# Convolution, feed-forward and banded attention trunk for one 512-token sequence

A Trainium2 kernel in Tile, and a series of changes to it. Each change is traced through the code, then its result is given.

The kernel runs a gated depthwise-convolution block and a feed-forward block, then banded attention with sinks and a second feed-forward block, on a residual of eight `[128, 512]` tiles `h`. Weight chunks stream through four `raw` slots in the order of `PLAN`; `advance` splits most of them into `whi` and `wlo` for three-term matmuls, and chunks in `FULL` are used unsplit. The sequence is convolved in two halves of 256 tokens: `h0` runs beside the `pw1` projections, and `h1` runs as a background generator that `tick` advances between weight fetches. TensorE accumulates in eight PSUM banks, while VectorE, ScalarE and GpSimd evacuate, convolve and normalise. Dependencies follow the recorded accesses of each tile, and slot reuse waits for the last reader of the older tile.

## The inputs

The reference program's inputs, by name, type and shape:

~~~text
x: float32 [1, 512, 1024]
norm_mix: float32 [2, 1024]
norm_ffn: float32 [2, 1024]
conv_w_pw1: float32 [1, 1024, 2048]
conv_b_pw1: float32 [1, 2048]
conv_w_dw: float32 [1, 31, 1024]
conv_b_dw: float32 [1, 1024]
conv_ln_g: float32 [1, 1024]
conv_ln_b: float32 [1, 1024]
conv_w_pw2: float32 [1, 1024, 1024]
conv_b_pw2: float32 [1, 1024]
norm_kv: float32 [1024]
w_kv: float32 [1024, 512]
w_q: float32 [1, 1024, 1024]
w_o: float32 [1, 1024, 1024]
sinks: float32 [1, 16]
rel_bias: float32 [32, 16]
ffn_w_up: float32 [2, 1024, 5632]
ffn_w_down: float32 [2, 2816, 1024]
norm_final: float32 [1024]
~~~

## The kernel

This version passes the check below.

~~~python
from contextlib import ExitStack
import numpy as np
import concourse.bass as bass
import concourse.tile as tile
from concourse import mybir
from concourse.masks import make_identity
from concourse._compat import with_exitstack
F32 = mybir.dt.float32
F32R = mybir.dt.float32r
AF = mybir.ActivationFunctionType
ALU = mybir.AluOpType
PSUM = bass.MemoryType.PSUM
DRAM = bass.MemoryType.DRAM
P = 128
D = 1024
S = 512
FF = 2816
KT = D // P
FT = FF // P
TAPS = 31
PAD = TAPS - 1
NH = 16
HD = 64
NBLK = S // P
BAND = 2 * P
NBUCKET = 32
EPS = 1e-6
NEG = -1e30
HALVES0 = ((0, 8), (8, 11))
HALVES1 = ((0, 6), (6, 11))
CONV0 = ((0, 14, 17),) * 6 + ((0, 12, 19), (16, 0, 15))
FULL = {("pw1", ct) for ct in range(KT)}
CONV1 = ((0, 18, 13),) * 8
RATE = 2.3
DIAGS = 1
Q_HEADS = [g * 8 + s * 4 + j for g in range(2) for j in range(4) for s in range(2)]
HEAD_COLS = np.concatenate([np.arange(h * HD, (h + 1) * HD) for h in Q_HEADS])
PARAM_COLS = {}
_c = 0
for _n, _k in (("mix0", 8), ("mix1", 8), ("ffn0", 8), ("ffn1", 8), ("b1", 16), ("bdw", 8),
               ("lng", 8), ("lnb", 8), ("b2", 8), ("kv", 8), ("fin", 8)):
    PARAM_COLS[_n] = _c
    _c += _k
NPARAM = _c
def chunk_plan():
    plan = []
    def pw2():
        for g in range(2):
            for kp in range(KT // 2):
                plan.append(("pw2", kp, g))
    def ffn(layer, lo, hi):
        for pair in range(lo, hi):
            for half in range(2):
                for which in range(2):
                    plan.append(("up", layer, pair, half, which))
        for g in range(2):
            for kp in range(lo, hi):
                plan.append(("down", layer, kp, g))
    for ct in range(KT):
        plan.append(("pw1", ct))
        plan.append(("pw1", KT + ct))
    for _ in range(2):
        pw2()
        ffn(0, *HALVES0[0])
    ffn(0, *HALVES0[1])
    for part in range(2):
        for half in range(2):
            plan.append(("kv", part, half))
    for g in range(2):
        for kp in range(KT // 2):
            plan.append(("q", kp, g))
    for part in range(2):
        for g in range(2):
            for kp in range(2):
                plan.append(("o", part * 2 + kp, g))
    ffn(1, *HALVES1[0])
    ffn(1, *HALVES1[1])
    return plan
PLAN = chunk_plan()
CHUNKS = list(dict.fromkeys(PLAN))
CHUNK_AT = {c: i for i, c in enumerate(CHUNKS)}
def lay_weights(w):
    out = np.empty((len(CHUNKS), P, 1024), np.float32)
    q = w["w_q"][0][:, HEAD_COLS]
    o = w["w_o"][0][HEAD_COLS, :]
    for i, c in enumerate(CHUNKS):
        if c[0] == "pw1":
            t = w["conv_w_pw1"][0][:, c[1] * P:(c[1] + 1) * P].reshape(KT, P, P)
        elif c[0] in ("kv", "up"):
            if c[0] == "kv":
                src, half, col = w["w_kv"], c[2], c[1] * 256
            else:
                src, half, col = w["ffn_w_up"][c[1]], c[3], c[4] * FF + c[2] * 256
            t = src[half * 512:(half + 1) * 512, col:col + 256].reshape(4, P, 256)
        else:
            src = {"pw2": w["conv_w_pw2"][0], "q": q, "o": o}.get(c[0])
            if src is None:
                src = w["ffn_w_down"][c[1]]
            kp, g = c[-2], c[-1]
            t = src[kp * 256:(kp + 1) * 256, g * 512:(g + 1) * 512].reshape(2, P, 512)
        out[i].reshape(P, t.shape[0], t.shape[2])[...] = t.transpose(1, 0, 2)
    return out
def lay_params(w):
    vecs = {
        "mix0": w["norm_mix"][0], "mix1": w["norm_mix"][1],
        "ffn0": w["norm_ffn"][0], "ffn1": w["norm_ffn"][1],
        "b1": w["conv_b_pw1"][0], "bdw": w["conv_b_dw"][0],
        "lng": w["conv_ln_g"][0], "lnb": w["conv_ln_b"][0],
        "b2": w["conv_b_pw2"][0], "kv": w["norm_kv"], "fin": w["norm_final"],
    }
    return np.concatenate([vecs[n].reshape(-1, P) for n in PARAM_COLS]).T.copy()
def band_onehot():
    dist = np.arange(128)
    half = NBUCKET // 2
    ratio = np.log(np.maximum(dist, 1).astype(np.float32) / half) / np.float32(np.log(128 / half))
    large = np.minimum(half + (ratio * (NBUCKET - half)).astype(np.int32), NBUCKET - 1)
    bucket = np.where(dist < half, dist, large)
    t = np.zeros((NBUCKET + 1, 3 * P), np.float32)
    t[NBUCKET, :] = 1.0
    for j in range(128, 256):
        t[NBUCKET, j] = 0.0
        t[bucket[255 - j], j] = 1.0
    return t
@with_exitstack
def hybrid_trunk(ctx: ExitStack, tc: tile.TileContext, xT, W, prm_in, wdw_in, sinks, relb, onehot, outT):
    nc = tc.nc
    cpool = ctx.enter_context(tc.tile_pool(name="const", bufs=1))
    quads = ctx.enter_context(tc.tile_pool(name="quads", bufs=11))
    wpool = ctx.enter_context(tc.tile_pool(name="wts", bufs=3))
    tmp = ctx.enter_context(tc.tile_pool(name="tmp", bufs=5))
    small = ctx.enter_context(tc.tile_pool(name="small", bufs=4))
    ps = ctx.enter_context(tc.tile_pool(name="ps", bufs=8, space=PSUM))
    dpool = ctx.enter_context(tc.tile_pool(name="dram", bufs=1, space=DRAM))
    ctr = [0]
    def uid(s):
        ctr[0] += 1
        return f"{s}{ctr[0]}"
    def bank():
        return ps.tile([P, 512], F32, tag="bank", name=uid("bank"))
    def quad(dt=F32R):
        return quads.tile([P, 4, 512], dt, tag="quad", name=uid("quad"))
    def temp():
        return tmp.tile([P, 512], F32, tag="tmp", name=uid("tmp"))
    def f32(ap):
        return ap.bitcast(F32)
    stream = {"dma": 0, "split": 0, "use": 0}
    raws, splits = {}, {}
    DMA_AHEAD, SPLIT_AHEAD = 6, 2
    lo_engine = [nc.vector]
    def load(upto):
        while stream["dma"] < min(len(PLAN), upto):
            i = stream["dma"]
            r = wpool.tile([P, 1024], F32, tag="raw", name=uid("raw"), bufs=4)
            nc.sync.dma_start(r, W[CHUNK_AT[PLAN[i]]])
            raws[i] = r
            stream["dma"] += 1
    def advance():
        u = stream["use"]
        load(u + DMA_AHEAD)
        while stream["split"] < min(len(PLAN), u + SPLIT_AHEAD):
            i = stream["split"]
            r = raws.pop(i)
            stream["split"] += 1
            if PLAN[i] in FULL:
                splits[i] = (r, None)
                continue
            hi = wpool.tile([P, 1024], F32R, tag="whi", name=uid("whi"))
            lo = wpool.tile([P, 1024], F32R, tag="wlo", name=uid("wlo"))
            nc.scalar.copy(hi, r)
            lo_engine[0].tensor_sub(lo, r, f32(hi))
            splits[i] = (hi, lo)
    background = []
    rate = [0]
    def tick(n):
        while n > 0 and background:
            if next(background[0], "end") == "end":
                background.pop(0)
            else:
                n -= 1
    def flush():
        tick(1 << 30)
    due = [0.0]
    def get(*key):
        advance()
        due[0] += rate[0]
        tick(int(due[0]))
        due[0] -= int(due[0])
        i = stream["use"]
        assert PLAN[i] == key, (PLAN[i], key)
        stream["use"] += 1
        hi, lo = splits.pop(i)
        n = {"pw1": 8, "kv": 4, "up": 4}.get(key[0], 2)
        sh = dict(a=n)
        return tuple(w and w.rearrange("p (a b) -> p a b", **sh) for w in (hi, lo))
    def mm3(out, w, x, start, stop):
        nc.tensor.matmul(out, w[0], x[0], start=start, stop=False)
        nc.tensor.matmul(out, w[0], x[1], start=False, stop=False)
        nc.tensor.matmul(out, w[1], x[0], start=False, stop=stop)
    class Act:
        def __init__(self, n, w=512):
            self.per = 2048 // w
            self.q = [tuple(quads.tile([P, self.per, w], F32R, tag="quad", name=uid("quad")) for _ in range(2))
                      for _ in range(-(-n // self.per))]
        def __getitem__(self, i):
            a, b = self.q[i // self.per]
            return a[:, i % self.per, :], b[:, i % self.per, :]
    h = [cpool.tile([P, 512], F32, tag=f"h{i}", name=f"h{i}") for i in range(KT)]
    prm = cpool.tile([P, NPARAM], F32, tag="prm", name="prm")
    nc.sync.dma_start(prm, prm_in)
    nc.sync.dma_start(h[0], xT[0])
    load(1)
    for i in range(1, KT):
        nc.sync.dma_start(h[i], xT[i])
        if i == 3:
            load(2)
    wdw = cpool.tile([P, KT, TAPS], F32, tag="wdw", name="wdw")
    nc.sync.dma_start(wdw, wdw_in)
    ident = cpool.tile([P, P], F32, tag="ident", name="ident")
    make_identity(nc, ident)
    ones_c = cpool.tile([P, 1], F32, tag="ones_c", name="ones_c")
    nc.gpsimd.memset(ones_c, 1.0)
    ones_m = cpool.tile([P, P], F32, tag="ones_m", name="ones_m")
    nc.gpsimd.memset(ones_m, 1.0)
    mean_m = cpool.tile([P, P], F32, tag="mean_m", name="mean_m")
    nc.gpsimd.memset(mean_m, 1.0 / D)
    mhalf = cpool.tile([P, 4], F32, tag="mhalf", name="mhalf")
    nc.gpsimd.memset(mhalf, -0.5)
    def col(name, i):
        c = PARAM_COLS[name] + i
        return prm[:, c:c + 1]
    warm = small.tile([P, 4], F32, tag="warm", name="warm")
    nc.scalar.copy(warm, mhalf)
    ALL = slice(0, S)
    HALF = (slice(0, 256), slice(256, 512))
    class Rms:
        def __init__(self, bc, tok=ALL, eng=None):
            self.acc = None
            self.bc, self.tok, self.w = bc, tok, tok.stop - tok.start
            self.eng = eng or nc.gpsimd
            self.stage = 0
        def add(self, t):
            sq = temp()[:, 0:self.w]
            nc.scalar.square(sq, t)
            if self.acc is None:
                self.acc = sq
            else:
                self.eng.tensor_add(sq, self.acc, sq)
                self.acc = sq
        def step1(self):
            if self.stage:
                return
            self.stage = 1
            n = self.w // P
            st = bank()
            for i in range(n):
                nc.tensor.matmul(st[:, i:i + 1], self.acc[:, i * P:(i + 1) * P], ones_c, start=True, stop=True)
            ms = small.tile([P, 4], F32, tag="ms", name=uid("ms"))
            nc.vector.tensor_scalar(ms[:, 0:n], st[:, 0:n], 1.0 / D, EPS, op0=ALU.mult, op1=ALU.add)
            self.rs = small.tile([P, 4], F32, tag="rs", name=uid("rs"))
            nc.gpsimd.tensor_tensor(self.rs[:, 0:n], ms[:, 0:n], mhalf[:, 0:n], op=ALU.pow)
            self.diag = temp()[:, 0:self.w]
            nc.vector.tensor_mul(self.diag.rearrange("p (n q) -> p n q", n=n),
                                 ident.unsqueeze(1).to_broadcast([P, n, P]),
                                 self.rs[:, 0:n].unsqueeze(2).to_broadcast([P, n, P]))
        def step2(self):
            self.step1()
            if self.stage == 2:
                return self.bc[:, self.tok]
            self.stage = 2
            pb = bank()[:, 0:self.w]
            nc.tensor.matmul(pb, ones_m, self.diag, start=True, stop=True)
            nc.scalar.copy(self.bc[:, self.tok], pb)
            return self.bc[:, self.tok]
    def new_bc():
        return tmp.tile([P, 512], F32, tag="rsbc", name=uid("rsbc"), bufs=2)
    def split_scaled(dst, src, g):
        nc.scalar.mul(dst[0], src, g)
        nc.vector.scalar_tensor_tensor(dst[1], src, g, f32(dst[0]), op0=ALU.mult, op1=ALU.subtract)
    def split(dst, src):
        nc.scalar.copy(dst[0], src)
        nc.vector.tensor_sub(dst[1], src, f32(dst[0]))
    def cut(pair, tok):
        return pair[0][:, tok], pair[1][:, tok]
    def down_group(keys, act_of, banks, on_step=None):
        nk = len(keys)
        for ci, (key, kts) in enumerate(keys):
            whi, wlo = get(*key)
            order = [(k, m) for k in range(2) for m in range(4)]
            if ci == nk - 1:
                order = [(k, m) for m in range(4) for k in range(2)]
            for k, m in order:
                sl = slice(m * P, (m + 1) * P)
                mm3(banks[m], (whi[:, k, sl], wlo[:, k, sl]), act_of(kts + k),
                    ci == 0 and k == 0, ci == nk - 1 and k == 1)
                if on_step is not None and ci < nk - 1 and m == 3:
                    on_step()
            if on_step is not None and ci == nk - 1:
                on_step()
                on_step()
    def ffn_part(layer, part, xg, tok, rms, on_h=None):
        lo, hi = (HALVES0, HALVES1)[layer][part]
        w = tok.stop - tok.start
        hid = Act(2 * (hi - lo), w)
        for pair in range(lo, hi):
            banks = [bank()[:, 0:w] for _ in range(4)]
            for half in range(2):
                for which in range(2):
                    whi, wlo = get("up", layer, pair, half, which)
                    order = [(k, m) for k in range(4) for m in range(2)]
                    if half == 1:
                        order = [(k, m) for m in range(2) for k in range(4)]
                    for k, m in order:
                        sl = slice(m * P, (m + 1) * P)
                        mm3(banks[which * 2 + m], (whi[:, k, sl], wlo[:, k, sl]), cut(xg[half * 4 + k], tok),
                            half == 0 and k == 0, half == 1 and k == 3)
                    if half == 0 and which == 1:
                        rms.step1()
            rs_bc = rms.step2()
            for m in range(2):
                t1, t2 = temp()[:, 0:w], temp()[:, 0:w]
                nc.vector.tensor_mul(t1, banks[m], rs_bc)
                nc.scalar.activation(t1, t1, AF.Silu)
                nc.vector.tensor_mul(t2, banks[2 + m], rs_bc)
                nc.gpsimd.tensor_mul(t2, t1, t2)
                split(hid[2 * (pair - lo) + m], t2)
        for g in range(2):
            banks = [bank()[:, 0:w] for _ in range(4)]
            down_group([(("down", layer, kp, g), 2 * (kp - lo)) for kp in range(lo, hi)],
                       lambda kt: hid[kt], banks)
            for m in range(4):
                t = h[g * 4 + m][:, tok]
                nc.vector.tensor_add(t, banks[m], t)
                if on_h is not None:
                    on_h(g * 4 + m)
    class Next:
        def __init__(self, gains, x=None, bc=None, tok=ALL):
            self.gains, self.tok = gains, tok
            self.x, self.rms = x, None
            self.bc = bc
        def on_h(self, i):
            if self.x is None:
                self.x = {self.gains[0]: Act(KT)}
            if self.rms is None:
                self.bc = new_bc() if self.bc is None else self.bc
                self.rms = Rms(self.bc, self.tok)
            g = self.gains[0]
            split_scaled(cut(self.x[g][i], self.tok), h[i][:, self.tok], col(g, i))
            self.rms.add(h[i][:, self.tok])
        def later(self):
            for g in self.gains[1:]:
                self.x[g] = Act(KT)
                for i in range(KT):
                    split_scaled(self.x[g][i], h[i], col(g, i))
                    yield
    r0 = Rms(new_bc())
    xr = Act(KT)
    xg = [q[:, i, :] for q in (quad(F32), quad(F32)) for i in range(4)]
    for i in range(KT):
        nc.vector.tensor_scalar(xg[i], h[i], col("mix0", i), None, op0=ALU.mult)
        split(xr[i], xg[i])
        if i == 0:
            advance()
    for i in range(KT):
        r0.add(h[i])
    with tc.tile_pool(name="conv", bufs=2) as cv:
        a_pad = []
        def pw1(ct):
            pa, pg = bank(), bank()
            def project(out, w, tok):
                for k in range(KT):
                    if w[1] is None:
                        nc.tensor.matmul(out[:, tok], w[0][:, k, :], xg[k][:, tok], start=k == 0, stop=k == KT - 1)
                    else:
                        mm3(out[:, tok], (w[0][:, k, :], w[1][:, k, :]), cut(xr[k], tok), k == 0, k == KT - 1)
            if ct < KT - 1:
                project(pa, get("pw1", ct), ALL)
                project(pg, get("pw1", KT + ct), ALL)
                flush()
                gate(ct, pa, pg, ALL)
            else:
                wa, wg = get("pw1", ct), get("pw1", KT + ct)
                flush()
                for tok in HALF:
                    qa, qg = (pa, pg) if tok.start == 0 else (bank(), bank())
                    project(qa, wa, tok)
                    project(qg, wg, tok)
                    gate(ct, qa, qg, tok)
                    if tok.start == 0:
                        yield
        def gate(ct, pa, pg, tok):
            w = tok.stop - tok.start
            if tok.start == 0:
                a = cv.tile([P, PAD + S], F32, tag=f"apad{ct}", name=uid("apad"), bufs=1)
                nc.gpsimd.memset(a[:, 0:PAD], 0.0)
                a_pad.append(a)
            a = a_pad[ct][:, PAD + tok.start:PAD + tok.stop]
            sig, ta = temp()[:, 0:w], temp()[:, 0:w]
            rs_bc = r0.step2()[:, tok]
            nc.vector.tensor_mul(sig, pg[:, tok], rs_bc)
            nc.vector.tensor_mul(ta, pa[:, tok], rs_bc)
            nc.scalar.activation(sig, sig, AF.Sigmoid, bias=col("b1", KT + ct))
            nc.vector.scalar_tensor_tensor(a, ta, col("b1", ct), sig, op0=ALU.add, op1=ALU.mult)
        dwhi = cv.tile([P, KT * TAPS], F32R, tag="dwhi", name="dwhi", bufs=1)
        dwlo = cv.tile([P, KT * TAPS], F32R, tag="dwlo", name="dwlo", bufs=1)
        neg_mean = cpool.tile([P, P], F32, tag="neg_mean", name="neg_mean")
        nc.gpsimd.memset(neg_mean, -1.0 / P)
        split((dwhi, dwlo), wdw.rearrange("p a b -> p (a b)"))
        last_dg = [quads.tile([P, CONV0[KT - 1][0], P], F32R, tag="quad", name=uid("dgq")) for _ in range(2)]
        def prebuild():
            n = CONV0[KT - 1][0]
            for j in range(0, n, 4):
                w = min(4, n - j)
                i = (KT - 1) * TAPS + j
                for dst, src in zip(last_dg, (dwhi, dwlo)):
                    nc.vector.tensor_mul(dst[:, j:j + w, :], ident.unsqueeze(1).to_broadcast([P, w, P]),
                                         f32(src[:, i:i + w]).unsqueeze(2).to_broadcast([P, w, P]))
        def diag(ct, j):
            if ct == KT - 1:
                return [q[:, j, :] for q in last_dg]
            pair = []
            for nm, src in (("dhi", dwhi), ("dlo", dwlo)):
                t = cv.tile([P, P], F32R, tag=nm, name=uid(nm), bufs=DIAGS)
                i = ct * TAPS + j
                nc.scalar.mul(t, ident, f32(src[:, i:i + 1]))
                pair.append(t)
            return pair
        W2 = 256
        class Conv:
            def __init__(self, ct, hf, n_pe, n_pool, n_dve):
                assert n_pe + n_pool + n_dve == TAPS
                self.a = a_pad[ct][:, hf * W2:(hf + 1) * W2 + PAD]
                self.ct, self.n_pe, self.n_pool = ct, n_pe, n_pool
            def tap(self, j):
                return wdw[:, self.ct, j:j + 1]
            def main(self, shift):
                a, n_pool = self.a, self.n_pool
                taps_d = list(range(self.n_pe + n_pool, TAPS))
                nd = len(taps_d)
                self.c = [cv.tile([P, W2], F32, tag=f"c{e}", name=uid("c")) for e in range(2)]
                self.acc, pi = None, 0
                for i, j in enumerate(taps_d):
                    while pi * nd < n_pool * (i + 1):
                        jp = self.n_pe + pi
                        pr = cv.tile([P, W2], F32, tag="pr", name=uid("pr"), bufs=4)
                        nc.scalar.mul(pr, a[:, jp:jp + W2], self.tap(jp))
                        if self.acc is not None:
                            nc.gpsimd.tensor_add(pr, self.acc, pr)
                        self.acc = pr
                        pi += 1
                    src, ci = a[:, j:j + W2], self.c[i % 2]
                    if i == 0:
                        nc.vector.tensor_scalar(ci, src, self.tap(j), col("bdw", self.ct), op0=ALU.mult, op1=ALU.add)
                    elif i == 1 and shift is None:
                        nc.vector.tensor_scalar(ci, src, self.tap(j), None, op0=ALU.mult)
                    else:
                        nc.vector.scalar_tensor_tensor(ci, src, self.tap(j), shift if i == 1 else ci,
                                                       op0=ALU.mult, op1=ALU.add)
                    if i == 0 and self.n_pe:
                        self.ax = [cv.tile([P, PAD + W2], F32R, tag=f"a{e}", name=uid("ax"), bufs=1) for e in range(2)]
                        split(self.ax, a)
                        self.dg = [diag(self.ct, k) for k in range(self.n_pe)]
                    yield
            def finish(self, yt):
                c, acc = self.c, self.acc
                if self.n_pe:
                    pc = bank()[:, 0:W2]
                    for j in range(self.n_pe):
                        mm3(pc, self.dg[j], cut(self.ax, slice(j, j + W2)), j == 0, j == self.n_pe - 1)
                    nc.vector.tensor_add(c[0], c[0], c[1])
                    if acc is not None:
                        nc.vector.tensor_add(c[0], acc, c[0])
                    nc.vector.tensor_add(yt, pc, c[0])
                else:
                    nc.gpsimd.tensor_add(c[0], c[0], acc)
                    nc.gpsimd.tensor_add(yt, c[0], c[1])
        class Half:
            def __init__(self, hf):
                self.hf = hf
                self.y = quads.tile([P, KT, W2], F32, tag="quad", name=uid("y"))
                self.sum = self.sqsum = self.shift = None
            def accumulate(self, name, acc, t, eng):
                if acc is None:
                    return t
                r = cv.tile([P, W2], F32, tag=name, name=uid(name))
                eng.tensor_add(r, acc, t)
                return r
            def main(self, ct, counts):
                self.cv = Conv(ct, self.hf, *counts)
                yield from self.cv.main(self.shift)
            def finish(self, ct):
                yt = self.y[:, ct, :]
                self.cv.finish(yt)
                if ct == 0:
                    return
                if ct == 1:
                    y0 = self.y[:, 0, :]
                    pm = bank()[:, 0:W2]
                    nc.tensor.matmul(pm, neg_mean, y0, start=True, stop=True)
                    self.shift = cv.tile([P, W2], F32, tag="shift", name=uid("shift"), bufs=1)
                    nc.scalar.copy(self.shift, pm)
                    nc.vector.tensor_add(y0, y0, self.shift)
                    nc.vector.tensor_add(yt, yt, self.shift)
                    self.sum = y0
                    self.sqsum = cv.tile([P, W2], F32, tag="sqsum", name=uid("sqsum"))
                    nc.scalar.square(self.sqsum, y0)
                sq = temp()[:, 0:W2]
                nc.scalar.square(sq, yt)
                last = ct == KT - 1
                self.sum = self.accumulate("ysum", self.sum, yt, nc.vector if last else nc.gpsimd)
                self.sqsum = self.accumulate("sqsum", self.sqsum, sq, nc.vector)
            def norm(self):
                bg = self.hf > 0
                st = bank()
                for n in range(2):
                    for e, src in enumerate((self.sum, self.sqsum)):
                        c = 2 * e + n
                        nc.tensor.matmul(st[:, c:c + 1], src[:, n * P:(n + 1) * P], ones_c, start=True, stop=True)
                mv = small.tile([P, 4], F32, tag="mv", name=uid("mv"))
                nc.vector.tensor_scalar(mv, st[:, 0:4], 1.0 / D, None, op0=ALU.mult)
                m2 = small.tile([P, 2], F32, tag="m2", name=uid("m2"))
                nc.vector.tensor_mul(m2, mv[:, 0:2], mv[:, 0:2])
                var = small.tile([P, 2], F32, tag="var", name=uid("var"))
                nc.vector.scalar_tensor_tensor(var, mv[:, 2:4], EPS, m2, op0=ALU.add, op1=ALU.subtract)
                if bg:
                    yield
                rr = small.tile([P, 4], F32, tag="rr", name=uid("rr"))
                nc.gpsimd.tensor_tensor(rr[:, 0:2], var, mhalf[:, 0:2], op=ALU.pow)
                nc.vector.tensor_mul(rr[:, 2:4], mv[:, 0:2], rr[:, 0:2])
                if bg:
                    yield
                dg = temp()
                nc.vector.tensor_mul(dg.rearrange("p (n q) -> p n q", n=4),
                                     ident.unsqueeze(1).to_broadcast([P, 4, P]),
                                     rr.unsqueeze(2).to_broadcast([P, 4, P]))
                if bg:
                    yield
                pb = bank()
                nc.tensor.matmul(pb, ones_m, dg, start=True, stop=True)
                if bg:
                    yield
                self.z = z = Act(KT, 256)
                for i in range(KT):
                    t = temp()[:, 0:256]
                    nc.vector.tensor_mul(t, self.y[:, i, :], pb[:, 0:256])
                    nc.vector.tensor_sub(t, t, pb[:, 256:512])
                    nc.scalar.activation(t, t, AF.Silu, scale=col("lng", i), bias=col("lnb", i))
                    split(z[i], t)
                    yield
        def pw2(z, nxt):
            for g in range(2):
                banks = [bank()[:, 0:256] for _ in range(4)]
                down_group([(("pw2", kp, g), 2 * kp) for kp in range(KT // 2)], lambda kt: z[kt], banks)
                for m in range(4):
                    i = g * 4 + m
                    t = h[i][:, nxt.tok]
                    nc.vector.scalar_tensor_tensor(t, banks[m], col("b2", i), t, op0=ALU.add, op1=ALU.add)
                    nxt.on_h(i)
        h0 = Half(0)
        rate[0] = 7
        for ct in range(KT):
            if ct > 0:
                background.append(h0.main(ct - 1, CONV0[ct - 1]))
            steps = pw1(ct)
            next(steps, None)
            if ct > 0:
                h0.finish(ct - 1)
            if ct == 1:
                prebuild()
        rate[0] = 0
        nc.scalar.activation(warm, a_pad[KT - 1][:, PAD:PAD + 4], AF.Silu)
        last = h0.main(KT - 1, CONV0[KT - 1])
        next(last)
        next(steps, None)
        for _ in last:
            pass
        h0.finish(KT - 1)
        for _ in h0.norm():
            pass
        h1 = Half(1)
        def second():
            for ct in range(KT):
                yield from h1.main(ct, CONV1[ct])
                h1.finish(ct)
                yield
            yield from h1.norm()
        background.append(second())
        rate[0] = RATE
        x0 = {"ffn0": Act(KT)}
        bc0 = new_bc()
        n0 = Next(("ffn0",), x0, bc0, HALF[0])
        pw2(h0.z, n0)
        ffn_part(0, 0, x0["ffn0"], HALF[0], n0.rms)
        flush()
        n1 = Next(("ffn0",), x0, bc0, HALF[1])
        pw2(h1.z, n1)
        ffn_part(0, 0, x0["ffn0"], HALF[1], n1.rms)
    class Both:
        def step1(self):
            pass
        def step2(self):
            return bc0
    nxt = Next(("kv", "mix1"))
    with tc.tile_pool(name="attn", bufs=2) as at:
        bias = at.tile([P, NH, BAND], F32, tag="bias", name="bias", bufs=1)
        lhs = at.tile([NBUCKET + 1, NH], F32, tag="lhs", name="lhs", bufs=1)
        oh = at.tile([NBUCKET + 1, 3 * P], F32, tag="oh", name="oh", bufs=1)
        sk = at.tile([P, NH], F32, tag="sk", name="sk", bufs=1)
        nc.sync.dma_start(sk, sinks.to_broadcast([P, NH]))
        nc.sync.dma_start(lhs[0:NBUCKET, :], relb)
        nc.sync.dma_start(oh, onehot)
        nc.vector.memset(lhs[NBUCKET:NBUCKET + 1, :], NEG)
        pf = bank()
        nc.tensor.matmul(pf[0:NH, 0:3 * P], lhs, oh, start=True, stop=True)
        fs = at.tile([NH, 3 * P], F32, tag="fs", name="fs", bufs=1)
        nc.vector.tensor_copy(fs, pf[0:NH, 0:3 * P])
        fd = dpool.tile([P, NH, 3 * P], F32, tag="fd", name="fd")
        nc.sync.dma_start(fd.rearrange("q h k -> h q k"), fs.unsqueeze(1).to_broadcast([NH, P, 3 * P]))
        nc.sync.dma_start(bias, bass.AP(tensor=fd.tensor, offset=fd.offset + 127,
                                        ap=[[NH * 3 * P - 1, P], [3 * P, NH], [1, BAND]]))
        ffn_part(0, 1, x0["ffn0"], ALL, Both(), nxt.on_h)
        x, rms = nxt.x, nxt.rms
        background.append(nxt.later())
        rate[0] = 2
        xkv = x["kv"]
        kq = quads.tile([P, 2, 2, 512], F32R, tag="quad", name="kq")
        vq = quads.tile([P, 2, 4, 256], F32R, tag="quad", name="vq")
        kb = [bank() for _ in range(2)]
        for half in range(2):
            whi, wlo = get("kv", 0, half)
            for k in range(4):
                for m in range(2):
                    sl = slice(m * P, (m + 1) * P)
                    mm3(kb[m], (whi[:, k, sl], wlo[:, k, sl]), xkv[half * 4 + k],
                        half == 0 and k == 0, half == 1 and k == 3)
        rms.step1()
        vb = [bank() for _ in range(4)]
        for half in range(2):
            whi, wlo = get("kv", 1, half)
            for k in range(4):
                xh, xl = xkv[half * 4 + k]
                for n in range(4):
                    ts = slice(n * P, (n + 1) * P)
                    mm3(vb[n][:, 0:256], (xh[:, ts], xl[:, ts]), (whi[:, k, :], wlo[:, k, :]),
                        half == 0 and k == 0, half == 1 and k == 3)
            if half == 0:
                rs_bc = rms.step2()
                rs = rms.rs
                for m in range(2):
                    t = temp()
                    nc.vector.tensor_mul(t, kb[m], rs_bc)
                    split((kq[:, 0, m, :], kq[:, 1, m, :]), t)
        flush()
        rate[0] = 0
        for n in range(4):
            t = temp()
            nc.vector.tensor_scalar(t[:, 0:256], vb[n][:, 0:256], rs[:, n:n + 1], None, op0=ALU.mult)
            split((vq[:, 0, n, :], vq[:, 1, n, :]), t[:, 0:256])
        qs = [None, None]
        os_ = [None, None]
        def q_evac(g, banks):
            qs[g] = (quad(), quad())
            for m in range(4):
                t = temp()
                nc.vector.scalar_tensor_tensor(t, banks[m], HD ** -0.5, rs_bc, op0=ALU.mult, op1=ALU.mult)
                split((qs[g][0][:, m, :], qs[g][1][:, m, :]), t)
        def unit(gp, g, n):
            off = HD * g
            rows = slice(off, off + HD)
            qt = slice(n * P, (n + 1) * P)
            k0 = max(n - 1, 0) * P
            nk = 1 if n == 0 else 2
            w = nk * P
            head0 = gp * 8 + g * 4
            sc = at.tile([P, 4, BAND], F32, tag="sc", name=uid("sc"))
            m4 = small.tile([P, 4], F32, tag="m4", name=uid("m4"))
            for hp in range(2):
                pb = bank().rearrange("p (a b) -> p a b", a=2)
                for e in range(2):
                    j = hp * 2 + e
                    qh, ql = qs[gp][0][rows, j, qt], qs[gp][1][rows, j, qt]
                    kh, kl = kq[rows, 0, gp, k0:k0 + BAND], kq[rows, 1, gp, k0:k0 + BAND]
                    mm3(pb[:, e, :], (qh, ql), (kh, kl), True, True)
                for e in range(2):
                    j = hp * 2 + e
                    nc.vector.tensor_tensor_reduce(
                        sc[:, j, 0:w], pb[:, e, 0:w], bias[:, head0 + j, BAND - w:BAND],
                        op0=ALU.add, op1=ALU.max, scale=1.0, scalar=sk[:, head0 + j:head0 + j + 1],
                        accum_out=m4[:, j:j + 1])
            yield
            nm = small.tile([P, 4], F32, tag="nm", name=uid("nm"))
            nc.vector.tensor_scalar(nm, m4, -1.0, None, op0=ALU.mult)
            es = small.tile([P, 4], F32, tag="es", name=uid("es"))
            nc.vector.tensor_sub(es, sk[:, head0:head0 + 4], m4)
            nc.scalar.activation(es, es, AF.Exp)
            sm = small.tile([P, 4], F32, tag="sm", name=uid("sm"))
            for j in range(4):
                nc.scalar.activation(sc[:, j, 0:w], sc[:, j, 0:w], AF.Exp, bias=nm[:, j:j + 1],
                                     accum_out=sm[:, j:j + 1])
            nc.vector.tensor_add(sm, sm, es)
            nc.vector.reciprocal(sm, sm)
            for j in range(4):
                nc.gpsimd.tensor_scalar(sc[:, j, 0:w], sc[:, j, 0:w], sm[:, j:j + 1], 0.0,
                                        op0=ALU.mult, op1=ALU.add)
            yield
            pts = []
            for kb_ in range(nk):
                pt = bank()
                for j in range(4):
                    nc.tensor.transpose(pt[:, j * P:(j + 1) * P], sc[:, j, kb_ * P:(kb_ + 1) * P], ident)
                hi = at.tile([P, 512], F32R, tag="pth", name=uid("pth"), bufs=2)
                lo = at.tile([P, 512], F32R, tag="ptl", name=uid("ptl"), bufs=2)
                nc.scalar.copy(hi, pt)
                nc.vector.tensor_sub(lo, pt, f32(hi))
                pts.append((hi, lo))
            yield
            po = bank()
            for kb_ in range(nk):
                blk = k0 // P + kb_
                vs = slice(gp * P, (gp + 1) * P)
                mm3(po, (vq[:, 0, blk, vs], vq[:, 1, blk, vs]), pts[kb_], kb_ == 0, kb_ == nk - 1)
            src = po[rows, :].rearrange("p (j q) -> p j q", j=4)
            if os_[gp] is None:
                os_[gp] = (quad(), quad())
            nc.scalar.copy(os_[gp][0][rows, :, qt], src)
            nc.vector.tensor_sub(os_[gp][1][rows, :, qt], src, f32(os_[gp][0][rows, :, qt]))
            yield
        def pipeline(gp):
            units = [unit(gp, g, n) for n in range(NBLK) for g in range(2)]
            done = 0
            for t in range(len(units) + 3):
                for d in (3, 2, 1, 0):
                    if 0 <= t - d < len(units):
                        next(units[t - d])
                yield
        def drain(it):
            for _ in it:
                pass
        xq = x["mix1"]
        banks = [bank() for _ in range(4)]
        down_group([(("q", kp, 0), 2 * kp) for kp in range(4)], lambda kt: xq[kt], banks)
        q_evac(0, banks)
        p0 = pipeline(0)
        banks = [bank() for _ in range(4)]
        down_group([(("q", kp, 1), 2 * kp) for kp in range(4)], lambda kt: xq[kt], banks,
                   on_step=lambda: next(p0, None))
        q_evac(1, banks)
        drain(p0)
        p1 = pipeline(1)
        nxt = Next(("ffn1",))
        for part in range(2):
            for g in range(2):
                banks = [bank() for _ in range(4)]
                down_group([(("o", part * 2 + kp, g), 2 * kp) for kp in range(2)],
                           lambda kt: (os_[part][0][:, kt, :], os_[part][1][:, kt, :]), banks,
                           on_step=(lambda: next(p1, None)) if part == 0 else None)
                for m in range(4):
                    i = g * 4 + m
                    nc.vector.tensor_add(h[i], banks[m], h[i])
                    if part == 1:
                        nxt.on_h(i)
            if part == 0:
                drain(p1)
    ffn_part(1, 0, nxt.x["ffn1"], ALL, nxt.rms)
    fin = Rms(new_bc())
    ffn_part(1, 1, nxt.x["ffn1"], ALL, nxt.rms, lambda i: fin.add(h[i]))
    rs_bc = fin.step2()
    for i in range(KT):
        t = temp()
        if i % 3 == 2:
            nc.scalar.mul(t, h[i], col("fin", i))
            nc.gpsimd.tensor_mul(t, t, rs_bc)
        else:
            nc.vector.scalar_tensor_tensor(t, h[i], col("fin", i), rs_bc, op0=ALU.mult, op1=ALU.mult)
        nc.sync.dma_start(outT[i], t)
def kernel(**inputs):
    import concourse.bacc as bacc
    from concourse.bass_utils import run_bass_kernel_spmd
    w = {k: np.asarray(v) for k, v in inputs.items()}
    arrays = {
        "in_xT_dram": np.ascontiguousarray(w["x"][0].T).reshape(KT, P, S),
        "in_W_dram": lay_weights(w),
        "in_prm_dram": lay_params(w),
        "in_wdw_dram": np.ascontiguousarray(
            w["conv_w_dw"][0].reshape(TAPS, KT, P).transpose(2, 1, 0)),
        "in_sinks_dram": np.ascontiguousarray(w["sinks"]),
        "in_relb_dram": np.ascontiguousarray(w["rel_bias"]),
        "in_onehot_dram": band_onehot(),
    }
    nc = bacc.Bacc("TRN2", target_bir_lowering=False, num_devices=1)
    args = [nc.dram_tensor(n, a.shape, mybir.dt.from_np(a.dtype), kind="ExternalInput").ap()
            for n, a in arrays.items()]
    args.append(nc.dram_tensor("out_0_dram", (KT, P, S), F32, kind="ExternalOutput").ap())
    with tile.TileContext(nc, schedule_with_timeline_sim=True) as tc:
        hybrid_trunk(tc, *args)
    r = run_bass_kernel_spmd(nc, [arrays], core_ids=[0])
    got = r.results[0]["out_0_dram"].reshape(D, S)
    return np.ascontiguousarray(got.T).reshape(1, S, D)
~~~

## The check

Each version is built for the chip and then run in the instruction-level simulator with its race detector on. The run must end, and the outputs must be finite and agree with the reference within bounds. A version can fail by a data race (a PSUM bank conflict among them), a semaphore race, a deadlock, NaN or inf, wrong values, a read of memory that it has not written, or a refusal by the build. The simulator fills memory that was never written with NaN and refuses most reads of bytes that still belong to an earlier tile. Tile gives a tile its slot at its first write; tiles of one tag take their slots in the order in which the code first writes them, while other ready work may be reordered; a deadlock over slots is found when the kernel is built.

## Change 1, to the kernel above

~~~diff
--- before.py
+++ after.py
@@ -1,4 +1,4 @@
-from contextlib import ExitStack
+from contextlib import ExitStack, nullcontext
 import numpy as np
 import concourse.bass as bass
 import concourse.tile as tile
@@ -432,13 +432,17 @@
                 self.ct, self.n_pe, self.n_pool = ct, n_pe, n_pool
             def tap(self, j):
                 return wdw[:, self.ct, j:j + 1]
-            def main(self, shift):
+            def main(self, shift, after):
                 a, n_pool = self.a, self.n_pool
                 taps_d = list(range(self.n_pe + n_pool, TAPS))
                 nd = len(taps_d)
                 self.c = [cv.tile([P, W2], F32, tag=f"c{e}", name=uid("c")) for e in range(2)]
                 self.acc, pi = None, 0
                 for i, j in enumerate(taps_d):
+                    if after is not None and i < 2:
+                        ctx2 = tc.issue_after(after)
+                    else:
+                        ctx2 = nullcontext()
                     while pi * nd < n_pool * (i + 1):
                         jp = self.n_pe + pi
                         pr = cv.tile([P, W2], F32, tag="pr", name=uid("pr"), bufs=4)
@@ -474,8 +478,8 @@
                     nc.gpsimd.tensor_add(c[0], c[0], acc)
                     nc.gpsimd.tensor_add(yt, c[0], c[1])
         class Half:
-            def __init__(self, hf):
-                self.hf = hf
+            def __init__(self, hf, after=None):
+                self.hf, self.after = hf, after
                 self.y = quads.tile([P, KT, W2], F32, tag="quad", name=uid("y"))
                 self.sum = self.sqsum = self.shift = None
             def accumulate(self, name, acc, t, eng):
@@ -486,7 +490,7 @@
                 return r
             def main(self, ct, counts):
                 self.cv = Conv(ct, self.hf, *counts)
-                yield from self.cv.main(self.shift)
+                yield from self.cv.main(self.shift, self.after)
             def finish(self, ct):
                 yt = self.y[:, ct, :]
                 self.cv.finish(yt)
@@ -542,7 +546,9 @@
                 for i in range(KT):
                     t = temp()[:, 0:256]
                     nc.vector.tensor_mul(t, self.y[:, i, :], pb[:, 0:256])
-                    nc.vector.tensor_sub(t, t, pb[:, 256:512])
+                    sub = nc.vector.tensor_sub(t, t, pb[:, 256:512])
+                    if i == 3:
+                        self.gate_ins = sub
                     nc.scalar.activation(t, t, AF.Silu, scale=col("lng", i), bias=col("lnb", i))
                     split(z[i], t)
                     yield
@@ -567,16 +573,16 @@
             if ct == 1:
                 prebuild()
         rate[0] = 0
-        nc.scalar.activation(warm, a_pad[KT - 1][:, PAD:PAD + 4], AF.Silu)
         last = h0.main(KT - 1, CONV0[KT - 1])
         next(last)
         next(steps, None)
+        nc.scalar.activation(warm, a_pad[KT - 1][:, PAD + S - 4:], AF.Silu)
         for _ in last:
             pass
         h0.finish(KT - 1)
         for _ in h0.norm():
             pass
-        h1 = Half(1)
+        h1 = Half(1, h0.gate_ins.ins)
         def second():
             for ct in range(KT):
                 yield from h1.main(ct, CONV1[ct])
~~~

The change records a `tensor_sub` of `h0.norm()` as `gate_ins`, passes its `.ins` to `Half(1)`, creates `ctx2` in `Conv.main`, and moves the `warm` Silu after `next(steps, None)`, onto the last columns of `a_pad[KT - 1]`. Two things are to be checked: whether `h0.gate_ins.ins` exists when `Half(1, ...)` is built, and whether the columns `warm` reads are written by then.

`for _ in h0.norm():` exhausts its generator before `h1 = Half(1, h0.gate_ins.ins)` is reached. The last loop of `norm` is `for i in range(KT)` with `KT` equal to 8, so `i == 3` occurs once and `self.gate_ins = sub` stores the value that the `tensor_sub` call returned. `gate_ins` therefore exists, and its `.ins` is what `tc.issue_after` is given. In `Conv.main`, `ctx2 = tc.issue_after(after)` is assigned but no `with` enters it, so no instruction is traced inside it and no edge arises. For `Half(0)`, `after` is `None` and `nullcontext()` is assigned.

`a_pad[KT - 1]` has `PAD + S` = 542 columns, and the slice `PAD + S - 4:` is columns 538–541. The first `next(steps, None)` for `ct` = 7 zeroes columns 0–29, writes 30–285 through `gate` and yields. `next(last)` reads only columns 0–285. The second `next(steps, None)` runs `gate` on `HALF[1]` and writes 286–541.

The Silu is traced after that call, so it depends on the VectorE write of the four columns it reads.

Verdict: it passes the check.

Result: the version passed the check.

## Change 2, on top of change 1

~~~diff
--- before.py
+++ after.py
@@ -452,13 +452,15 @@
                         self.acc = pr
                         pi += 1
                     src, ci = a[:, j:j + W2], self.c[i % 2]
-                    if i == 0:
-                        nc.vector.tensor_scalar(ci, src, self.tap(j), col("bdw", self.ct), op0=ALU.mult, op1=ALU.add)
-                    elif i == 1 and shift is None:
-                        nc.vector.tensor_scalar(ci, src, self.tap(j), None, op0=ALU.mult)
-                    else:
-                        nc.vector.scalar_tensor_tensor(ci, src, self.tap(j), shift if i == 1 else ci,
-                                                       op0=ALU.mult, op1=ALU.add)
+                    with ctx2:
+                        if i == 0:
+                            nc.vector.tensor_scalar(ci, src, self.tap(j), col("bdw", self.ct),
+                                                    op0=ALU.mult, op1=ALU.add)
+                        elif i == 1 and shift is None:
+                            nc.vector.tensor_scalar(ci, src, self.tap(j), None, op0=ALU.mult)
+                        else:
+                            nc.vector.scalar_tensor_tensor(ci, src, self.tap(j), shift if i == 1 else ci,
+                                                           op0=ALU.mult, op1=ALU.add)
                     if i == 0 and self.n_pe:
                         self.ax = [cv.tile([P, PAD + W2], F32R, tag=f"a{e}", name=uid("ax"), bufs=1) for e in range(2)]
                         split(self.ax, a)
@@ -573,10 +575,10 @@
             if ct == 1:
                 prebuild()
         rate[0] = 0
+        nc.scalar.activation(warm, a_pad[KT - 1][:, PAD + S - 4:], AF.Silu)
         last = h0.main(KT - 1, CONV0[KT - 1])
         next(last)
         next(steps, None)
-        nc.scalar.activation(warm, a_pad[KT - 1][:, PAD + S - 4:], AF.Silu)
         for _ in last:
             pass
         h0.finish(KT - 1)
~~~

The change wraps the tap instructions of `Conv.main` in `with ctx2:` and moves the `warm` Silu, with its slice unchanged, ahead of `h0.main` and `next(steps, None)`. Two things are to be checked: whether the edges from `tc.issue_after(after)` close no cycle with the slots of `c0` and `c1`, and whether every column of `a_pad[KT - 1]` that `warm` reads is written before that read.

`gate_ins` is traced inside `h0.norm()`, before `Half(1, ...)` exists, and each edge puts a later VectorE tap of `h1` behind it. Tags `c0` and `c1` have 2 slots each. The first `h1` tiles are the ninth of their tags, and they reuse slots freed by `h0.finish(6)`, which is traced before `norm`. `gate_ins` needs only `h0.y`, `pb` and a temporary, none of which reads an `h1` tile, so no cycle closes.

`a_pad[KT - 1]` has 542 columns. When the loop over `ct` ends, `pw1(7)` stands at its `yield`: the memset has written columns 0–29 and `gate` on `HALF[0]` has written 30–285. The Silu comes next and reads `PAD + S - 4:`, columns 538–541. Only `gate` on `HALF[1]`, run by the later `next(steps, None)`, writes 286–541.

Accesses are ordered as traced, so that write must wait for the Silu's read. The read meets never-written bytes of the `apad` tile. No line reads `warm`, so no output depends on these bytes, yet the simulator refuses the read.

Verdict: it reads memory that it has not written, or goes out of bounds.

Result: the version read memory that it had not written, or went out of bounds.

~~~text
RuntimeError: Attempt to read data for sbuf tensor apad228_1070 (id: 233) accessed memory that's uninitialized
~~~

## Change 3, on top of change 1

~~~diff
--- before.py
+++ after.py
@@ -29,7 +29,7 @@
 HALVES0 = ((0, 8), (8, 11))
 HALVES1 = ((0, 6), (6, 11))
 CONV0 = ((0, 14, 17),) * 6 + ((0, 12, 19), (16, 0, 15))
-FULL = {("pw1", ct) for ct in range(KT)}
+FULL = {("pw1", ct) for ct in range(0, KT, 2)}
 CONV1 = ((0, 18, 13),) * 8
 RATE = 2.3
 DIAGS = 1
@@ -452,13 +452,15 @@
                         self.acc = pr
                         pi += 1
                     src, ci = a[:, j:j + W2], self.c[i % 2]
-                    if i == 0:
-                        nc.vector.tensor_scalar(ci, src, self.tap(j), col("bdw", self.ct), op0=ALU.mult, op1=ALU.add)
-                    elif i == 1 and shift is None:
-                        nc.vector.tensor_scalar(ci, src, self.tap(j), None, op0=ALU.mult)
-                    else:
-                        nc.vector.scalar_tensor_tensor(ci, src, self.tap(j), shift if i == 1 else ci,
-                                                       op0=ALU.mult, op1=ALU.add)
+                    with ctx2:
+                        if i == 0:
+                            nc.vector.tensor_scalar(ci, src, self.tap(j), col("bdw", self.ct),
+                                                    op0=ALU.mult, op1=ALU.add)
+                        elif i == 1 and shift is None:
+                            nc.vector.tensor_scalar(ci, src, self.tap(j), None, op0=ALU.mult)
+                        else:
+                            nc.vector.scalar_tensor_tensor(ci, src, self.tap(j), shift if i == 1 else ci,
+                                                           op0=ALU.mult, op1=ALU.add)
                     if i == 0 and self.n_pe:
                         self.ax = [cv.tile([P, PAD + W2], F32R, tag=f"a{e}", name=uid("ax"), bufs=1) for e in range(2)]
                         split(self.ax, a)
@@ -573,6 +575,7 @@
             if ct == 1:
                 prebuild()
         rate[0] = 0
+        nc.scalar.activation(warm, a_pad[KT - 1][:, PAD:PAD + 4], AF.Silu)
         last = h0.main(KT - 1, CONV0[KT - 1])
         next(last)
         next(steps, None)
~~~

The change limits `FULL` to even `pw1` chunks, wraps the tap instructions in `with ctx2:`, and adds a second `warm` Silu before `h0.main`. Two things are to be checked: whether the `whi` and `wlo` slots suffice while `wa`, `wg` and the chunk split ahead are live, and whether the edges from `tc.issue_after(after)` leave every first tap of `h1` schedulable.

`("pw1", 7)` is chunk 14 of `PLAN` and is now split, as is `("pw1", 15)`, chunk 15. `get("pw1", 7)` splits chunks below 14 + 2, and `get("pw1", 15)` splits below 15 + 2, which adds chunk 16. `whi` and `wlo` have 3 slots each, exactly enough for 14, 15 and 16. Their previous holders end with chunk 13, whose last matmuls belong to `ct` = 6. Between the two halves of `pw1(7)` no line calls `get`, so no fourth split is requested before `project` last reads `wa` and `wg`. For odd `ct`, `w[1]` is not `None`, and `mm3` reads `xr`, which the gate projections already use.

Every edge joins `gate_ins`, traced in `h0.norm()`, to a later `h1` tap with `i < 2`. `gate_ins` depends on work traced before it, and every `h1` tap is traced after it, so no tap precedes it by need. A fresh context is made for each `i`, and `with ctx2:` closes before `yield`, so it covers no foreign instruction.

The added Silu reads columns 30–33, which the first `gate` wrote.

Verdict: it passes the check.

Result: the version passed the check.

## Change 4, on top of change 3

~~~diff
--- before.py
+++ after.py
@@ -29,7 +29,7 @@
 HALVES0 = ((0, 8), (8, 11))
 HALVES1 = ((0, 6), (6, 11))
 CONV0 = ((0, 14, 17),) * 6 + ((0, 12, 19), (16, 0, 15))
-FULL = {("pw1", ct) for ct in range(0, KT, 2)}
+FULL = {("pw1", ct) for ct in range(KT)}
 CONV1 = ((0, 18, 13),) * 8
 RATE = 2.3
 DIAGS = 1
@@ -575,7 +575,6 @@
             if ct == 1:
                 prebuild()
         rate[0] = 0
-        nc.scalar.activation(warm, a_pad[KT - 1][:, PAD:PAD + 4], AF.Silu)
         last = h0.main(KT - 1, CONV0[KT - 1])
         next(last)
         next(steps, None)
~~~

The change restores `FULL` to the `pw1` chunks `("pw1", 0)` to `("pw1", 7)` and removes the earlier `warm` Silu, leaving the one after `next(steps, None)`. Two things are to be checked: whether the four `raw` slots can hold unsplit chunks until their last matmul while `load` runs `DMA_AHEAD`, and whether the remaining `warm` read of `a_pad[KT - 1]` follows the second `gate` that writes those columns.

Chunks 0, 2, ..., 14 of `PLAN` are `("pw1", ct)` and now keep their `raw` slot until their last matmul; odd chunks release theirs after the copy and subtraction. `load` traces up to `u + 6` while `raw` has 4 slots, so a DMA may wait. Take `pw1(7)`, whose chunk 14 is held across both halves: at `use` = 15, chunks up to 20 are traced. Chunks 15 and 16 free their slots once split, so 14, 17, 18 and 19 can hold all four and 20 waits. Chunk 14's last reader is `project(qa, wa, tok)` on `HALF[1]`, which reads no other chunk. Slots are granted in code order, so the oldest unreleased chunk holds one or can take one. No circle forms.

The remaining Silu reads `PAD + S - 4:`, columns 538–541 of 542. `gate` on `HALF[1]` writes 286–541 inside `next(steps, None)`, which is traced just before it.

That VectorE write precedes the ScalarE read as a recorded dependency, so all four columns hold data.

Verdict: it passes the check.

Result: the version passed the check.
